# A change to a kernel

A Trainium2 kernel in raw Bass. Each change is traced through the code before it is run; then its result is given, and at the end why.

## The inputs

From the reference program:

~~~python
D_MODEL = 1024
BATCH = 1
SEQ = 1024
DEPTH = 1
CHUNK = 64
Q_BLOCK = 128
NORM_EPS = 1e-6
GDN_HEADS = 4
GDN_HEAD_DIM = 128
GDN_WIDTH = GDN_HEADS * GDN_HEAD_DIM
CONV_WIDTH = 4
MLA_HEADS = 8
MLA_NOPE_DIM = 64
MLA_ROPE_DIM = 32
MLA_V_DIM = 64
MLA_Q_RANK = 256
MLA_KV_RANK = 128
MLA_WIDTH = MLA_HEADS * MLA_V_DIM
ROPE_THETA = 10000.0
MIX_WIDTH = GDN_WIDTH + MLA_WIDTH
D_FF = 4 * D_MODEL
IN_SIZES = (GDN_WIDTH, GDN_WIDTH, GDN_WIDTH, GDN_WIDTH, GDN_HEADS, GDN_HEADS,
            MLA_Q_RANK, MLA_KV_RANK, MLA_ROPE_DIM)
IN_WIDTH = 4 * GDN_WIDTH + 2 * GDN_HEADS + MLA_Q_RANK + MLA_KV_RANK + MLA_ROPE_DIM
CONV_WIDTH_2 = 512
CONV_GROUPS = 8
CONV_TAPS = 3
N_HEADS = 8
HEAD_DIM = 64
ATTN_WIDTH = N_HEADS * HEAD_DIM
D_FF_2 = 4 * D_MODEL
N_MOD = 6
EPS = 1e-6
IN_COLS = 3 * CONV_WIDTH_2 + 3 * ATTN_WIDTH + 2 * D_MODEL
_drawn_inputs = setup_inputs
def setup_inputs(seed=0):
    out = dict(first_inputs(seed))
    for name, value in second_inputs(seed + 1).items():
        if name != "x":
            out[name + "_2"] = value
    return out
def setup_inputs(seed=0):
    import zlib
    import numpy as np
    out = dict(_drawn_inputs(seed))
    spreads = {}
    factors = {'q_norm': 3.555,
     'b_ada_2': 5.437,
     'g_post_mix_2': 4.236,
     'g_pre_mlp_2': 4.196,
     'g_post_mlp_2': 4.137}
    for name, (base, spread) in spreads.items():
        noise = np.random.default_rng([zlib.crc32(name.encode()), seed]).standard_normal(out[name].shape)
        drawn = base * np.exp(spread * noise) if base else spread * noise
        out[name] = __import__('jax').numpy.asarray(drawn.astype(out[name].dtype))
    for name, factor in factors.items():
        out[name] = (out[name] * factor).astype(out[name].dtype)
    return out
~~~

## The kernel

This version passes the check below. Parts that the changes do not touch are left out, as marked.

~~~python
import math
from contextlib import ExitStack
import concourse.bass as bass
import numpy as np
from concourse import mybir
F32 = mybir.dt.float32
F32R = mybir.dt.float32r
I32 = mybir.dt.int32
ALU = mybir.AluOpType
ACT = mybir.ActivationFunctionType
AX_X = mybir.AxisListType.X
P = 128
D = 1024
SEQ = 1024
NT = SEQ // P
KD = D // P
HALF = 512
EPS = 1e-6
D_FF = 4 * D
GDN_HEADS = 4
# ... lines 21 to 37 left out
GDN_PANELS = 3 * GDN_HEADS
# ... lines 39 to 106 left out
LAT_GROUPS = ((0, 0), (1, 0), (0, 1), (1, 1), (2, 0), (2, 1), (3, 0), (3, 1))
LAT_BANKS = (7, 0, 1, 2, 3, 6, 4, 5)
V_BANKS = (4, 5, 7, 0, 1, 2, 3, 6)
def mla_chunk_count(i, n):
    return MLA_CHUNKS * i + n + 1 if i < 2 else (MLA_CHUNKS + 2) * i - 3 + n + 1 + (1 if n >= 2 else 0)
def mla_sum_count(i, half):
    if half == 0:
        return (MLA_CHUNKS + 2) * i + 13 if i < MLA_PAIRS - 1 else (MLA_CHUNKS + 2) * MLA_PAIRS - 1
    return mla_chunk_count(i + 2, 1) + 1 if i < MLA_PAIRS - 2 else (MLA_CHUNKS + 2) * MLA_PAIRS - (2 if i == MLA_PAIRS - 2 else 0)
def lagged(i, before, s, lag, items):
    if s >= lag:
        return i, s - lag
    return None if before is None else (before, items + s - lag)
TWO_PI = 2 * math.pi
TWO_PI_MID = math.floor((TWO_PI - 6.28125) * 2 ** 21) / 2 ** 21
TWO_PI_PARTS = (6.28125, TWO_PI_MID, TWO_PI - 6.28125 - TWO_PI_MID)
ROUND = 1.5 * 2.0 ** 23
PI_BELOW = 3.1415925
C_ID, C_ONES, C_CSUM, C_STRICT, C_CHUNK = 0, 128, 256, 384, 512
LEVELS = (1, 2, 4, 8, 16, 32)
C_LEVEL = 640
C_ID64 = C_LEVEL + CHUNK * len(LEVELS)
C_CSUM64 = C_ID64 + CHUNK
C_KEYCAP = C_CSUM64 + CHUNK
C_FREQ = C_KEYCAP + P
C_SIGN = C_FREQ + 1
C_QUARTER = C_SIGN + 1
C_QUARTER_ANGLE = C_QUARTER + 1
N_CONST = C_QUARTER_ANGLE + 1
V_MIXPRE, V_FFNPRE, V_QN, V_KVN, V_CONV = 0, 8, 16, 18, 19
V_GPREMIX2 = V_CONV + CONV_W * GDN_PANELS
V_GPREMLP2 = V_GPREMIX2 + KD
V_CONV2 = V_GPREMLP2 + KD
N_VEC = V_CONV2 + CONV2_TAPS * (CONV2 // P)
N_BADA = N_MOD * KD
N_VEC2 = N_BADA + KD
def constants():
    c = np.zeros((P, N_CONST), np.float32)
    r, k = np.arange(P)[:, None], np.arange(P)[None, :]
    same = r // CHUNK == k // CHUNK
    c[:, C_ID:C_ID + P] = r == k
    c[:, C_ONES:C_ONES + P] = 1.0
    c[:, C_CSUM:C_CSUM + P] = same & (r <= k)
    c[:, C_STRICT:C_STRICT + P] = same & (k < r)
    c[:, C_CHUNK:C_CHUNK + P] = same
    for n, s in enumerate(LEVELS):
        c[:, C_LEVEL + n * CHUNK:C_LEVEL + (n + 1) * CHUNK] = ((k[:, :CHUNK] // s) % 2 == 1) & (r % CHUNK // s == k[:, :CHUNK] // s - 1)
    c[:, C_KEYCAP:C_KEYCAP + P] = np.where(k < r, 0.0, SB_MASKED)
    c[:, C_ID64:C_ID64 + CHUNK] = r % CHUNK == k[:, :CHUNK]
    c[:, C_CSUM64:C_CSUM64 + CHUNK] = r % CHUNK <= k[:, :CHUNK]
    j = np.arange(ROPE // 2)
    freq = (ROPE_THETA ** (-2.0 * j / ROPE)).astype(np.float32)
    c[:, C_FREQ] = np.tile(freq, 8)
    c[0:2 * ROPE, C_SIGN] = 1.0
    c[2 * ROPE:P, C_SIGN] = np.tile(np.repeat([-1.0, 1.0], ROPE // 2), 2)
    c[0:2 * ROPE, C_QUARTER] = 0.25
    c[0:2 * ROPE, C_QUARTER_ANGLE] = 0.25 * TWO_PI
    return c
class Ring:
    SLOTS = 4
    def __init__(self, sem, total, raws, his, los, after=None):
        self.raw, self.hi, self.lo = raws, his, los
        self.nraw, self.nslab, self.total = len(raws), len(his), total
        self.raw_full = [sem(f"w_raw_full{r}") for r in range(self.SLOTS)]
        self.carrier = sem("wait_carrier")
        self.hi_done, self.split_done, self.used = sem("w_hi_done"), sem("w_split_done"), sem("w_slab_used")
        self.base = after.base + after.total if after else 0
        self.first_raw = min(self.nraw, after.nraw) if after else self.nraw
        self.first_slab = min(self.nslab, after.nslab) if after else self.nslab
        self.fills = after.fills_after if after else [0] * self.SLOTS
        self.fills_after = [self.fills[r] + (len(range(r, total, self.nraw)) if r < self.nraw else 0)
                            for r in range(self.SLOTS)]
    def credit(self, eng):
        eng.sem_inc(self.split_done, self.SLOTS)
        eng.sem_inc(self.used, self.SLOTS)
    def start(self, sp):
        sp.wait_ge(self.split_done, self.SLOTS + self.base)
    def start_split(self, pool):
        pool.wait_ge(self.used, self.SLOTS + self.base)
    def behind(self, n0, j, first, slots):
        return first if isinstance(n0, int) and n0 + j < slots else slots
    def load(self, sp, n0, j, view, src):
        r = j % self.nraw
        sp.wait_ge(self.split_done, n0 + (self.SLOTS + self.base + j - self.behind(n0, j, self.first_raw, self.nraw) + 1))
        sp.sem_inc(self.carrier, 1)
        sp.dma_start(view(self.raw[r]), src).then_inc(self.raw_full[r], 16)
    def split(self, pool, n0, trips, j, width=1024):
        r, s = j % self.nraw, j % self.nslab
        pool.wait_ge(self.raw_full[r], trips * 16 + (self.fills[r] * 16 + 16))
        pool.wait_ge(self.used, n0 + (self.SLOTS + self.base + j - self.behind(n0, j, self.first_slab, self.nslab) + 1))
        pool.sem_inc(self.carrier, 1)
        pool.tensor_scalar(self.hi[s][:, 0:width], self.raw[r][:, 0:width], 1.0, 0.0, ALU.mult, ALU.add)\
            .then_inc(self.hi_done, 1)
        pool.wait_ge(self.hi_done, n0 + (self.base + j + 1))
        pool.tensor_tensor(self.lo[s][:, 0:width], self.raw[r][:, 0:width], self.hi[s][:, 0:width].bitcast(F32),
                           ALU.subtract).then_inc(self.split_done, 1)
    def ready(self, pe, n0, j):
        pe.wait_ge(self.split_done, n0 + (self.SLOTS + self.base + j + 1))
    def panel_done(self, eng, n0, j):
        eng.wait_ge(self.used, n0 + (self.SLOTS + self.base + j + 1))
class Chain:
    def __init__(self, eng, s):
        self.eng, self.s, self.base, self.n = eng, s, 0, 0
    def link(self, ins):
        ins.then_inc(self.s, 1)
        self.n += 1
        self.eng.wait_ge(self.s, self.base + self.n)
    def loop(self, i, per):
        self.start = self.base + self.n
        self.base, self.n, self.per = self.start + i * per, 0, per
    def end(self, trips):
        assert self.n == self.per, (self.n, self.per)
        self.base, self.n = self.start + trips * self.per, 0
def two_blocks(nc, d, out):
    ctx = ExitStack()
    with ctx:
        sems = {}
        def sem(name):
            if name not in sems:
                sems[name] = ctx.enter_context(nc.semaphore(name))
            return sems[name]
        SB0 = 16512
        def sb(name, kb, shape, dt=F32):
            t = nc.alloc_sbuf_tensor_at(name, list(shape), dt, offset=SB0 + int(kb * 1024))
            return t
        consts = sb("consts", 0, [P, N_CONST])
        vec = sb("vec_cols", 6.75, [P, N_VEC])
        vec2 = sb("vec2_cols", 7.25, [P, N_VEC2])
        mod = sb("mod_cols", 7.53125, [P, N_BADA])
        ssq = sb("ssq", 7.75, [P, NT])
        rstd = sb("rstd", 7.78125, [P, NT])
        mean_sq = sb("mean_sq", 7.8125, [P, NT])
        scale2 = sb("scale2_cols", 7.84375, [P, 2 * KD])
        half_neg = sb("minus_half", 7.90625, [P, 64])
        ident = consts[:, C_ID:C_ID + P]
        ones = consts[:, C_ONES:C_ONES + P]
        raws = [sb(f"raw{r}", 9 + 4 * r, [P, 1024]) for r in range(4)]
        slab_hi = [sb(f"slab_hi{s}", 25 + 8 * s, [P, 1024], F32R) for s in range(4)]
        slab_lo = [sb(f"slab_lo{s}", 29 + 8 * s, [P, 1024], F32R) for s in range(4)]
        acc = sb("acc", 57, [P, NT, D])
        act_lo = sb("act_lo", 89, [P, KD, SEQ], F32R)
        act_hi = sb("act_hi", 121, [P, KD, SEQ], F32R)
        resid = sb("resid", 153, [P, NT, D])
        norm_tmp = [sb(f"norm_tmp{i}", 199 + 2 * i, [P, HALF]) for i in range(4)]
        junk = [sb(f"squares_junk{i}", 189 + 4 * i, [P, D]) for i in range(2)]
        junk_relu = sb("squares_junk_relu", 201, [P, D])
        junk_ffn = [sb(f"squares_junk_ffn{i}", 121 + 4 * i, [P, D]) for i in range(2)]
        x_tok = sb("x_tok", 121, [P, NT, D])
        in_hi = sb("in_hi", 57, [P, KD, SEQ], F32R)
        in_lo = sb("in_lo", 89, [P, KD, SEQ], F32R)
        qkv = sb("qkv_feat", 121, [P, GDN_PANELS, SEQ])
        gate = sb("gate_tok", 169, [P, NT, GDN_W])
        lat = sb("lat_tok", 185, [P, NT, TAIL_W + ROPE])
        gate_tanh = [sb(f"gate_tanh{i}", 203 + 2 * i, [P, HALF]) for i in range(2)]
        out_norm_row = sb("out_norm_row", 49, [P, P])
        xpad = sb("conv_in", 199.25, [P, SEQ + CONV_W - 1])
        conv_y = sb("conv_y", 49, [P, SEQ])
        conv_t = sb("conv_tanh", 53, [P, SEQ])
        ss_gdn = sb("ss_gdn", 203.5, [P, NT, GDN_PANELS])
        vec_rows = sb("vec_rows", 185, [P, P])
        vec2_rows = sb("vec2_rows", 185.5, [P, P])
        mix = sb("mix_tok", 57, [P, NT, GDN_W])
        o_f = sb("mla_out_feat", 73, [P, MLA_PAIRS, SEQ])
        cq_f = sb("cq_feat", 89, [P, 2, SEQ])
        ckv_f = sb("ckv_feat", 97, [P, SEQ])
        trig = sb("rope_trig", 21, [P, SEQ])
        v_t = sb("v_tok", 101, [P, NT, MLA_HEADS, V_DIM])
        rope_t = sb("rope_tmp", 117, [P, SEQ])
# ... lines 275 to 284 stand in the diff
        lat_junk = [sb(f"lat_junk{i}", 199.25 + 1.5 * i, [P, Q_RANK + KV_RANK]) for i in range(2)]
        lat_ss = sb("lat_ss", 204.25, [P, 2 * NT])
        lat_ms = sb("lat_ms", 204.3125, [P, 2 * NT])
        lat_rstd = sb("lat_rstd", 204.375, [P, 2 * NT])
        pos_i = sb("pos_i", 53, [P, SEQ], I32)
        ang = sb("rope_ang", 49, [P, SEQ])
        turns = sb("rope_turns", 53, [P, SEQ])
        def small(name, slot):
            return sb(name, 205.5 + 0.125 * slot, [P, NT, GDN_HEADS])
        g_tok = sb("g_by_token", 205.5, [P, 6 * NT, GDN_HEADS])
        g_cum, g_rk, g_eps, g_eg, g_cd, g_cv = [g_tok[:, n * NT:(n + 1) * NT, :] for n in range(6)]
        g_arg, g_exp, g_sp, g_la, g_beta, g_tot, g_ekd, g_bk = [
            small(n, 6 + i) for i, n in enumerate(
                ["g_arg", "g_exp", "g_softplus", "g_log_a", "g_beta", "g_total", "g_exp_tail", "g_beta_rk"])]
        g_blk = sb("g_by_block", 198, [P, 6, NT, GDN_BLOCKS])
        G_CUM, G_KEY, G_EPS, G_EG, G_CD, G_CV = range(6)
        g_u = sb("g_exp_plus_1", 204.5, [P, NT, GDN_HEADS])
        a_log_b = sb("a_log_bc", 207.375, [P, GDN_HEADS])
        dt_b = sb("dt_bias_bc", 207.40625, [P, GDN_HEADS])
        ea_b = sb("exp_a_log", 207.4375, [P, GDN_HEADS])
        def head_tile(name, kb):
            return sb(name, kb, [P, GDN_HEADS, P])
        def tile_pair(name, kb):
            return [head_tile(f"{name}{a}", kb + 2 * a) for a in range(2)]
        def blocks(name, kb):
            return [sb(f"{name}{a}", kb + a, [P, GDN_BLOCKS, CHUNK]) for a in range(2)]
        k_w, v_b, u_s, w_t, k_d, o_i = (tile_pair(n, kb) for n, kb in (
            ("k_w", 25), ("v_b", 29), ("u", 41), ("w_T", 45), ("k_dec", 49), ("o_inter", 53)))
        e_d, a_t, m_s, t_f = ([blocks(f"{n}{x}_", kb + 2 * x) for x in range(2)]
                              for n, kb in (("decay", 89), ("a_T", 93), ("a_level", 97), ("t_inv", 101)))
        t_r = [blocks(f"t_inv_T{x}_", 105 + 2 * x) for x in range(3)]
        y_s, p_t = blocks("level_y", 111), blocks("p_T", 113)
        def t_home(i):
            return (0, 2, 1)[i % 3]
        def t_slot(i, n):
            return (t_home(i), t_home(i - 1) if i else 1)[n % 2]
        state = tile_pair("state", 115)
        v_n = sb("v_new", 119, [P, 2, P])
        s_dec, o_s, o_sq, o_n = (head_tile(n, kb) for n, kb in (
            ("state_dec", 187), ("o_tok", 192), ("o_sq", 194), ("o_normed", 196)))
        e_last = sb("exp_g_last", 204.5, [P, NT, 2, GDN_HEADS])
        o_ss = sb("o_ss", 189, [P, GDN_BLOCKS])
        o_ms = sb("o_ms", 189.03125, [P, GDN_BLOCKS])
        o_rstd = sb("o_rstd", 189.0625, [P, GDN_BLOCKS])
        hid_hi = sb("hid_hi", 185, [P, 2, SEQ], F32R)
        hid_lo = sb("hid_lo", 193, [P, 2, SEQ], F32R)
        relu_t = [sb(f"relu{i}", 201 + 2 * i, [P, HALF]) for i in range(2)]
        relu_sq = sb("relu_sq", 205, [P, HALF])
        mixt_hi = sb("mixt_hi", 89, [P, KD, SEQ], F32R)
        mixt_lo = sb("mixt_lo", 121, [P, KD, SEQ], F32R)
        mix_post_row = sb("mix_post_row", 185, [P, D])
        ffn_post_row = sb("ffn_post_row", 21, [P, D])
        gate_rows = [sb(f"gate_row{i}", 17 + 4 * i, [P, D]) for i in range(2)]
        ada = [sb(f"w_ada{i}", 17 + 4 * i, [P, KD, P]) for i in range(2)]
        cg_t = sb("c_gate", 193, [P, SEQ])
        conv2_y = sb("conv2_y", 197, [P, SEQ])
        vpad = sb("conv2_in", 203, [P, SEQ + CONV2_TAPS - 1])
        y_hi = sb("conv2_out_hi", 57, [P, CONV2_PANELS, SEQ], F32R)
        y_lo = sb("conv2_out_lo", 73, [P, CONV2_PANELS, SEQ], F32R)
        merged = sb("merged_feat", 153, [P, KD, SEQ])
        conv_gate = [sb(f"conv_gate{i}", 185 + 4 * i, [P, SEQ]) for i in range(2)]
        v2 = sb("v2_tok", 185, [P, NT, SB_HEADS, SB_DIM])
        q2 = [sb(f"q2_feat{i}", kb, [P, SEQ]) for i, kb in enumerate((17, 81))]
        k2 = [sb(f"k2_feat{i}", kb, [P, SEQ]) for i, kb in enumerate((21, 85))]
        sb_rest = [sb(f"sb_rest{i}", kb, [P, SEQ]) for i, kb in enumerate((41, 77))]
        sb_w = [sb(f"sb_weights{i}", kb, [P, w]) for i, (kb, w) in enumerate(((73, HALF), (75, HALF), (49, SEQ), (53, SEQ)))]
        sb_at = [sb(f"sb_weights_t{i}", kb, [P, HALF]) for i, kb in enumerate((201, 203, 205, 45))]
        o2 = sb("o2_feat", 57, [P, CONV2_PANELS, SEQ])
        o2_hi = sb("o2_feat_hi", 73, [P, CONV2_PANELS, SEQ], F32R)
        o2_lo = sb("o2_feat_lo", 185, [P, CONV2_PANELS, SEQ], F32R)
        attn_gate = [sb(f"attn_gate{i}", 57 + 4 * i, [P, SEQ]) for i in range(2)]
        attn_part = [sb(f"attn_part{i}", 65 + 4 * i, [P, SEQ]) for i in range(2)]
# ... lines 357 to 363 stand in the diff
        R6 = Ring(sem, 2 * KD, raws, slab_hi, slab_lo, R5)
        R7 = Ring(sem, 4, raws, slab_hi, slab_lo, R6)
        R8 = Ring(sem, SB_HEADS, raws[:2], slab_hi[:2], slab_lo[:2], R7)
        R9 = Ring(sem, 2 * KD, raws, slab_hi, slab_lo, R8)
        R10 = Ring(sem, 16, raws[:2], slab_hi, slab_lo, R9)
        R11 = Ring(sem, 4 * FFN_STEPS, raws[:2], slab_hi, slab_lo, R10)
        MERGE_GATES = ((6, 0), (0, 2))
        MERGE_PROJS = ((2, 4), (4, 6))
        EARLY, LATE = range(NT // 2), range(NT // 2, NT)
        FFN_NORMS = [("ffn_post", 0), ("ffn_post", 1), ("ffn_post", 2), ("n3", 0), ("n3", 1), ("ffn_post", 3), ("n3", 2), ("ffn_post", 4),
                     ("n3", 3), ("ffn_post", 5), ("ffn_post", 6), ("ffn_post", 7), ("n3", 4), ("n3", 5), ("n3", 6), ("n3", 7)]
        NORM_ORDER = [("n1", t) for t in range(NT)]
        for halves in (("mix_post", "n2"), None, ("mix_post2", "n4")):
            NORM_ORDER += [(tag, t) for part in (EARLY, LATE) for tag in halves for t in part] if halves else FFN_NORMS
        NORM_ORDER += [("ffn_post2", t) for t in range(NT)]
        NORM_AT = {key: n for n, key in enumerate(NORM_ORDER)}
        TURNS = {"n1": 0, "mixt": 16, "n2": 24, "n3": 40, "n4": 56}
        SCALES = ["n1", "n2", "n3", "n4"]
        def turn_bank(tag, h, k):
            return 4 * h + k % 4
        SHIFTED = ["n3", "n4"]
        x1_spill = nc.dram_tensor("x1_spill", [NT, P, D], F32, kind="Internal").ap()
        w_in2 = d["w_in_2"][0].rearrange("(k p) n -> p k n", p=P)
        w_pc = d["w_proj_conv_2"][0].rearrange("(k p) n -> p k n", p=P)
        w_pa = d["w_proj_attn_2"][0].rearrange("(k p) n -> p k n", p=P)
        w_out2 = d["w_out_2"][0].rearrange("(k p) n -> p k n", p=P)
        w_up2 = d["w_mlp_in_2"][0].rearrange("(k p) n -> p k n", p=P)
        w_ada = d["w_ada_2"][0].rearrange("(k p) n -> p k n", p=P)
        w_in = d["w_in"][0].rearrange("(k p) n -> p k n", p=P)
        w_out = d["w_out"][0].rearrange("(k p) n -> p k n", p=P)
        w_up = d["w_up"][0].rearrange("(k p) n -> p k n", p=P)
        w_down = d["w_down"][0].rearrange("(s p) n -> s p n", p=P)
        w_down2 = d["w_mlp_out_2"][0].rearrange("(s p) n -> s p n", p=P)
        x_tiles = d["x"][0].rearrange("(t p) d -> t p d", p=P)
        T_COLS = [(GATE_COL, HALF), (TAIL_COL, TAIL_W)]
        def mix_pre_gain(k):
            return vec[:, V_MIXPRE + k:V_MIXPRE + k + 1]
        def half_view(n):
            return lambda raw: raw[:, 0:2 * n].rearrange("p (j n) -> p j n", j=2)
        def panel_view(raw):
            return raw[:, :].rearrange("p (k n) -> p k n", n=P)
        block = ctx.enter_context(nc.Block())
        @block.sync
        def _(sp):
            def x_load(t):
                sp.dma_start(x_tok[:, t, :], x_tiles[t]).then_inc(sem(f"x_in{t}"), 16)
            def token_slab(m):
                (col, n), j = T_COLS[m // 4], m % 4
                R1.load(sp, 0, m, half_view(n), w_in[:, 2 * j:2 * j + 2, col:col + n])
            for t in EARLY:
                x_load(t)
            sp.dma_start(consts[:], d["consts"]).then_inc(sem("consts_in"), 16)
            for name, row, n in (("mix_pre_norm", V_MIXPRE, KD), ("ffn_pre_norm", V_FFNPRE, KD), ("q_norm", V_QN, 2),
                                 ("kv_norm", V_KVN, 1), ("g_pre_mix_2", V_GPREMIX2, KD),
                                 ("g_pre_mlp_2", V_GPREMLP2, KD)):
                sp.dma_start(vec_rows[row:row + n, :], d[name][0].rearrange("(k p) -> k p", p=P))\
                    .then_inc(sem("vec_in"), 16)
            sp.dma_start(vec_rows[V_CONV:V_CONV + CONV_W * GDN_PANELS, :],
                         d["conv_w"][0].rearrange("w (k p) -> (w k) p", p=P)).then_inc(sem("vec_in"), 16)
            sp.dma_start(vec_rows[V_CONV2:N_VEC, :],
                         d["conv_w_2"][0].rearrange("w (k p) -> (w k) p", p=P)).then_inc(sem("vec_in"), 16)
            sp.dma_start(vec2_rows[0:N_BADA, :], d["b_ada_2"][0].rearrange("(k p) -> k p", p=P))\
                .then_inc(sem("vec_in"), 16)
            sp.dma_start(vec2_rows[N_BADA:N_VEC2, :], d["c_2"][0].rearrange("(k p) -> k p", p=P))\
                .then_inc(sem("vec_in"), 16)
            token_slab(0)
            for t in LATE:
                x_load(t)
            for m in range(1, 4):
                token_slab(m)
            sp.dma_start(a_log_b[:], d["a_log"][0].partition_broadcast(P)).then_inc(sem("gdn_vec_in"), 16)
            sp.dma_start(dt_b[:], d["dt_bias"][0].partition_broadcast(P)).then_inc(sem("gdn_vec_in"), 16)
            sp.dma_start(out_norm_row[:], d["gdn_out_norm"][0].partition_broadcast(P)).then_inc(sem("gdn_vec_in"), 16)
# ... lines 437 to 447 stand in the diff
                if i == 1:
                    R2.panel_done(sp, 0, GDN_PANELS - 1)
                    sp.dma_start(w_kv[:], d["w_kv_up"][0]).then_inc(sem("w_kv_in"), 16)
                if i:
                    sp.wait_ge(sem("mla_proj"), mla_chunk_count(i - 1, MLA_CHUNKS - 1))
                for h in range(2):
                    c, r, x = (2 * i + h) * DQK, h * ROPE, 2 * ROPE + h * ROPE
                    parts = ((wq_nope[:, :, h * NOPE:(h + 1) * NOPE], w_q_up[:, :, c:c + NOPE]),
                             (wq_rope[:, :, r:r + ROPE], w_q_up[:, :, c + NOPE:c + DQK]),
                             (wq_rope[:, :, x:x + half], w_q_up[:, :, c + NOPE + half:c + DQK]),
                             (wq_rope[:, :, x + half:x + ROPE], w_q_up[:, :, c + NOPE:c + NOPE + half]),
                             (wk[:, h * NOPE:(h + 1) * NOPE], d["w_kv_up"][0][:, (2 * i + h) * P:(2 * i + h) * P + NOPE]))
                    for dst, src in parts:
                        sp.dma_start(dst, src).then_inc(sem("mla_w_in"), 16)
            def projection_load(ring, w, m):
                c, j = m // 4 % 2, m % 4
                ring.load(sp, 0, m, half_view(HALF), w[:, 2 * j:2 * j + 2, c * HALF:(c + 1) * HALF])
            sp.wait_ge(sem("kk_prod"), 2)
            for m in range(16):
                projection_load(R3, w_out, m)
                if m == 3:
                    sp.wait_ge(sem("gdn_out_done"), NT)
                    for t in range(NT):
                        sp.dma_start(resid[:, t, :], x_tiles[t]).then_inc(sem(f"x_in{t}"), 16)
                    sp.dma_start(mix_post_row[:], d["mix_post_norm"][0].partition_broadcast(P)).then_inc(sem("post_gain_in"), 16)
            def ffn_loads(ring, up, down):
                with sp.Fori(0, FFN_STEPS) as i:
                    for j in range(2):
                        ring.load(sp, 4 * i, j, panel_view, up[:, :, bass.ds((2 * i + j) * P, P)])
                    for j in range(2):
                        ring.load(sp, 4 * i, 2 + j, lambda raw: raw[:, :], down[2 * i + j])
            ffn_loads(R4, w_up, w_down)
            def w2_panel(col, j):
                return w_in2[:, :, bass.ds(col + j * P, P)]
            def conv_loads(i, slabs=range(3)):
                for j in slabs:
                    R5.load(sp, 3 * i, j, panel_view, w2_panel(CONV2_ORDER[j] * CONV2, i))
            conv_loads(0, range(2))
            sp.wait_ge(sem("ada_used"), N_MOD * KD + 2)
            conv_loads(0, range(2, 3))
            with sp.Fori(0, CONV2_PANELS - 1) as i:
                conv_loads(i + 1)
            def merge_loads(ring, gate_col, proj, i, slabs=range(4)):
                for j in slabs:
                    if j < 2:
                        ring.load(sp, 4 * i, j, panel_view, w2_panel(gate_col, 2 * i + j))
                    else:
                        ring.load(sp, 4 * i, j, lambda raw: raw[:, 0:HALF].rearrange("p (k n) -> p k n", n=P),
                                  proj[:, :, bass.ds((2 * i + j - 2) * P, P)])
            sp.wait_ge(sem("resid_done"), 2 * NT)
            merge_loads(R6, IN2_GA, w_pc, 0)
            with sp.Fori(0, KD // 2 - 1) as i:
                merge_loads(R6, IN2_GA, w_pc, i + 1)
            for j in range(4):
                R7.load(sp, 0, j, half_view(HALF), w_in2[:, 2 * j:2 * j + 2, IN2_V:IN2_V + HALF])
            with sp.Fori(0, SB_HEADS // 2) as i:
                R8.load(sp, 2 * i, 0, panel_view, w2_panel(IN2_Q, i))
                R8.load(sp, 2 * i, 1, panel_view, w2_panel(IN2_K, i))
            merge_loads(R9, IN2_GB, w_pa, 0, range(2))
            sp.wait_ge(sem("sb_o_done"), SB_HEADS + 2)
            merge_loads(R9, IN2_GB, w_pa, 0, range(2, 4))
            with sp.Fori(0, KD // 2 - 1) as i:
                merge_loads(R9, IN2_GB, w_pa, i + 1)
            for m in range(16):
                projection_load(R10, w_out2, m)
            ffn_loads(R11, w_up2, w_down2)
            out_tiles = out[0].rearrange("(t p) d -> t p d", p=P)
            for t in range(NT):
                sp.wait_ge(sem("resid_done"), 3 * NT + t + 1)
                sp.dma_start(out_tiles[t], resid[:, t, :]).then_inc(sem("out_stored"), 16)
            sp.wait_ge(sem("out_stored"), NT * 16)
        @block.gpsimd
        def _(pool):
            R1.credit(pool)
            pool.sem_inc(sem("conv_done"), 1)
            pool.sem_inc(sem("conv_in_done"), 2)
            pool.sem_inc(sem("ss_gdn_done"), 2)
            for name, credit in (("proj_read", 1), ("mla_o_done", 1),
                                 ("mla_exp_done", 2)):
                pool.sem_inc(sem(name), credit)
            pool.sem_inc(sem("ffn_hid"), FFN_CREDIT)
            for name, credit in (("kk_prod", 1), ("o_taken", 1), ("o_ss_done", 1), ("ada_used", 2), ("ada_read", 1), ("c2_cg_read", 1), ("c2_v_done", 1), ("c2_y_done", 1),
                                 ("m_gate_read", 2), ("m_done", 2), ("sb_o_done", 2)):
                pool.sem_inc(sem(name), credit)
            pch = Chain(pool, sem("pool_chain"))
            pch.link(pool.memset(half_neg[:], -0.5))
            def norm_rstd(tag, tiles):
                for t in tiles:
                    n, col = NORM_AT[tag, t], slice(t, t + 1)
                    pool.wait_ge(sem("norm_sq_done"), n + 1)
                    pool.tensor_scalar(mean_sq[:, col], ssq[:, col], 1.0 / D, EPS, ALU.mult, ALU.add)\
                        .then_inc(sem("norm_mean_done"), 1)
                    pool.wait_ge(sem("norm_mean_done"), n + 1)
                    pool.tensor_tensor(rstd[:, col], mean_sq[:, col], half_neg[:, 0:1], ALU.pow)\
                        .then_inc(sem("norm_rstd_done"), 1)
            norm_rstd("n1", EARLY)
            for m in range(8):
# ... lines 545 to 551 stand in the diff
            pool.tensor_scalar(lat_ms[:, 0:NT], lat_ss[:, 0:NT], 1.0 / Q_RANK, EPS, ALU.mult, ALU.add)
            pch.link(pool.tensor_scalar(lat_ms[:, NT:], lat_ss[:, NT:], 1.0 / KV_RANK, EPS, ALU.mult, ALU.add))
            pool.tensor_tensor(lat_rstd[:], lat_ms[:], half_neg[:, 0:2 * NT], ALU.pow).then_inc(sem("lat_rstd_done"), 1)
            with pool.Fori(0, GDN_PANELS // 3 - 1) as i:
                for j in range(3):
                    R2.split(pool, 3 * i + 3, i + 1, j)
            pool.wait_ge(sem("ss_gdn_done"), 2 * GDN_HEADS + 3)
            pool.tensor_scalar(g_eps[:], ss_gdn[:, :, 1:1 + GDN_HEADS], EPS * P * P, 4 * EPS * EPS * P * P, ALU.mult, ALU.add)\
                .then_inc(sem("qk_norm_done"), 1)
            pch.link(pool.tensor_scalar(g_rk[:], ss_gdn[:, :, 1 + GDN_HEADS:1 + 2 * GDN_HEADS], 1.0, 4 * EPS,
                                        ALU.mult, ALU.add))
            expo = half_neg[:, 0:NT * GDN_HEADS].rearrange("p (t h) -> p t h", h=GDN_HEADS)
            pool.tensor_tensor(g_rk[:], g_rk[:], expo, ALU.pow).then_inc(sem("qk_norm_done"), 1)
            def each_block(mask):
                return consts[:, mask:mask + CHUNK].unsqueeze(1).broadcast_to([P, GDN_BLOCKS, CHUNK])
            def gdn_levels(i, n):
                for a in range(2):
                    if i or n >= 3:
                        pool.wait_ge(sem("y_prod"), 10 * i + (2 * (n - 3) + a + 1))
                    pool.wait_ge(sem("a_t_done"), 2 * i + a + 1)
                    pool.tensor_tensor(m_s[(n + i) % 2][a][:], a_t[i % 2][a][:], each_block(C_LEVEL + n * CHUNK), ALU.mult)\
                        .then_inc(sem("level_done"), 1)
            def gdn_decayed_state(i, k):
                a, c = k // 2, k % 2
                pool.wait_ge(sem("state_done"), 4 * i + k + 1)
                pool.tensor_tensor(s_dec[:], state[c][:], e_last[:, 2 * i + a, c, :].unsqueeze(2).broadcast_to([P, GDN_HEADS, P]),
                                   ALU.mult).then_inc(sem("s_dec_done"), 1)
            def gdn_out_rstd(i, a):
                pool.wait_ge(sem("o_ss_done"), 2 * i + a + 2)
                pool.sem_inc(sem("wait_carrier"), 1)
                pool.tensor_tensor(o_ms[:], o_ss[:], g_blk[:, G_EPS, 2 * i + a, :], ALU.add).then_inc(sem("o_ms_done"), 1)
                pool.wait_ge(sem("o_ms_done"), 2 * i + a + 1)
                pool.tensor_tensor(o_rstd[:], o_ms[:], half_neg[:, 0:GDN_HEADS], ALU.pow).then_inc(sem("o_rstd_done"), 1)
            def gdn_pair(i):
                last = i == GDN_PAIRS - 1
                if i == 0:
                    gdn_levels(i, 1)
                gdn_levels(i, 2)
                for n in range(1, 5):
                    if i:
                        gdn_decayed_state(i - 1, n - 1)
                    if n >= 2:
                        gdn_levels(i, n + 1)
                    if n == 1:
                        for a in range(2):
                            pool.tensor_tensor(e_d[i % 2][a][:], e_d[i % 2][a][:], each_block(C_CSUM64), ALU.mult)\
                                .then_inc(sem("p_decay_done"), 1)
                    if i and n == 4:
                        gdn_out_rstd(i - 1, 0)
                if i:
                    gdn_out_rstd(i - 1, 1)
                if not last:
                    gdn_levels(i + 1, 1)
            pool.wait_ge(sem("e_last_done"), 2)
            pool.wait_ge(sem("g_scales_done"), 2)
            for i in range(GDN_PAIRS):
                gdn_pair(i)
# ... lines 609 to 619 left out
            def ffn_splits(ring, i, slabs):
                for j in slabs:
                    ring.split(pool, 4 * i, (4 // ring.nraw) * i + j // ring.nraw, j)
            def projection_splits(ring, following, post, pre, first=0):
                for m in range(first, 12):
                    ring.split(pool, 0, m // ring.nraw, m)
                norm_rstd(post, EARLY)
                norm_rstd(pre, EARLY)
                for m in range(12, 16):
                    ring.split(pool, 0, m // ring.nraw, m)
# ... lines 630 to 671 left out
        def _(pe):
# ... lines 673 to 732 left out
            token_chunk(R1, 0, HALF, in_hi, in_lo, late_half, sem("gate_prod"))
            token_chunk(R1, 4, TAIL_W, in_hi, in_lo, lambda t: pe.wait_ge(sem("gate_silu"), t + 1), sem("tail_prod"))
            pe.wait_ge(sem("lat_done"), NT)
            def gdn_panel(i, j):
                p = 3 * i + j
                R2.ready(pe, 3 * i, j)
                pe.wait_ge(sem("conv_in_done"), p + 1)
                b = 2 * j
                panel(R2.hi[j], R2.lo[j], in_hi, in_lo, (b, b + 1), KD, (sem("panel_half"), R2.used))
# ... lines 742 to 747 left out
            with pe.Fori(0, GDN_PANELS // 3 - 1) as i:
# ... lines 749 to 758 left out
            gdn_panel(GDN_PANELS // 3 - 1, 0)
# ... lines 760 to 762 left out
            for j in range(1, 3):
                gdn_panel(GDN_PANELS // 3 - 1, j)
            pe.wait_ge(sem("lat_norm_done"), 1)
            pe.wait_ge(sem("e_last_done"), 2)
            for (kind, h), b in zip(LAT_GROUPS, LAT_BANKS):
                c0, m = ((LAT_CQ, P), (LAT_CQ + P, P), (LAT_CKV, P), (LAT_KR - ROPE, 3 * ROPE))[kind]
                if b == 6:
                    pe.wait_ge(sem("ss_gdn_done"), GDN_PANELS + 2)
                elif b < 6:
                    pe.wait_ge(sem("conv_in_done"), GDN_PANELS + b // 2)
# ... lines 773 to 775 left out
            def mla_project(i, n):
# ... lines 777 to 786 left out
                if n < 4:
                    w = (wq_nope, wq_rope)[n // 2]
                    for k in range(2):
                        mm = pe.matmul(out, w[:, k, :], cq_f[:, k, cols], start=(k == 0), stop=(k == 1))
                else:
                    mm = pe.matmul(out, wk[:], ckv_f[:, cols], start=True, stop=True)
# ... lines 793 to 809 left out
            def mla_turn(i, s):
                pe.wait_ge(sem("mla_exp_done"), SB_ITEMS * i + s + 3)
                for n, g in enumerate(sb_groups(s)):
# ... lines 813 to 818 left out
            def mla_outputs(i, t):
# ... lines 820 to 822 left out
                for b in range(t + 1):
                    for h in range(2):
                        pt = probs_t[sb_groups(2 * t + h)[b // 4] % 4]
# ... lines 826 to 828 left out
            def mla_sums(i, half):
# ... lines 830 to 835 left out
                for t in range(4):
                    for h in range(2):
                        rec = sm_rec[:, h, 4 * half + t:4 * half + t + 1].broadcast_to([P, V_DIM])
# ... lines 839 to 862 left out
            for t, b in enumerate(V_BANKS):
# ... lines 864 to 1151 left out
            def conv_step(i, first):
                for j, free in enumerate(("c2_cg_read", "c2_v_done", "c2_y_done")):
# ... lines 1154 to 1222 left out
            def sb_turn(i, s):
                pe.wait_ge(sem("sb_arg_done"), SB_ITEMS * i + s + 1)
                for n, g in enumerate(sb_turns(s)):
# ... lines 1226 to 1294 left out
        def _(act):
# ... lines 1296 to 1326 left out
            for h, tiles in enumerate((EARLY, LATE)):
# ... lines 1328 to 1336 left out
            for t in range(NT):
                if t < NT - 1:
                    act.wait_ge(sem("gate_prod"), t + 1)
                else:
                    R1.panel_done(act, 0, 3)
# ... lines 1342 to 1344 left out
            for t in range(NT):
                if t < NT - 1:
                    act.wait_ge(sem("tail_prod"), t + 1)
                else:
                    R1.panel_done(act, 0, 7)
# ... lines 1350 to 1367 left out
            def conv_panel(i, j):
# ... lines 1369 to 1374 left out
                R2.panel_done(act, 3 * i, j)
# ... lines 1376 to 1391 left out
            with act.Fori(0, GDN_PANELS // 3 - 1) as i:
# ... lines 1393 to 1404 left out
            conv_panel(GDN_PANELS // 3 - 1, 0)
# ... lines 1406 to 1409 left out
            conv_panel(GDN_PANELS // 3 - 1, 1)
            conv_panel(GDN_PANELS // 3 - 1, 2)
# ... lines 1412 to 1418 left out
            def mla_exp(i, s, before):
# ... lines 1420 to 1424 left out
                act.activation(probs[s % SB_SLOTS][:, 0:n], ps[:, 2 * h:2 * h + 2, :].rearrange("p b n -> p (b n)")[:, 0:n],
                               ACT.Exp, bias=sm_neg[:, h, t:t + 1], scale=scale, accum_out=sm_sum[:, h, t:t + 1])\
                    .then_inc(sem("mla_exp_done"), 1)
            def mla_probs_out(i, s):
                for n, g in enumerate(sb_groups(s)):
# ... lines 1430 to 1433 left out
                    act.copy(probs_t[g % 4][:, 0:w], ps[:, 4 + g % 2, 0:w]).then_inc(sem("mla_pt_done"), 1)
# ... lines 1435 to 1451 left out
            for t, b in enumerate(V_BANKS):
# ... lines 1453 to 1534 left out
            def out_projection(ring, run, post, pre, scale, bias=None):
                def take(half, c, t):
                    if t < 3:
                        act.wait_ge(sem("mixed_prod"), 12 * run + 3 * (2 * half + c) + t + 1)
                    else:
                        ring.panel_done(act, 0, 8 * half + 4 * c + 3)
# ... lines 1541 to 1565 left out
            def ffn_hidden(ring, run, i, q):
# ... lines 1567 to 1569 left out
                else:
                    ring.panel_done(act, 4 * i, j)
# ... lines 1572 to 1623 left out
            with act.Fori(0, CONV2_PANELS) as i:
                R5.panel_done(act, 3 * i, 0)
# ... lines 1626 to 1629 left out
            def merge_gates(ring, run, gates):
                with act.Fori(0, KD // 2) as i:
                    for j in range(2):
                        ring.panel_done(act, 4 * i, j)
# ... lines 1634 to 1637 left out
            for t in range(NT):
                if t < NT - 1:
                    act.wait_ge(sem("v2_prod"), t + 1)
                else:
                    R7.panel_done(act, 0, 3)
# ... lines 1643 to 1645 left out
            def sb_take_projection(i, n):
                j, h = n // 2, n % 2
                if h == 0:
                    act.wait_ge(sem("panel_half"), 2 * i + (GDN_PANELS + j + 1))
                else:
                    R8.panel_done(act, 2 * i, j)
# ... lines 1652 to 1669 left out
            def sb_weights_out(i, s):
                for n, g in enumerate(sb_turns(s)):
# ... lines 1672 to 1706 left out
            act.wait_ge(R9.split_done, R9.SLOTS + R9.base + R9.total)
            for run, gain in enumerate(("g_post_mix_2", "g_post_mlp_2")):
                act.dma_start(gate_rows[run][:], d[gain][0].partition_broadcast(P)).then_inc(sem("post_gain_in"), 16)
            R9.panel_done(act, 0, 2 * KD - 3)
# ... lines 1711 to 1731 left out
        def _(dve):
# ... lines 1733 to 1752 left out
            for h, tiles in enumerate((EARLY, LATE)):
# ... lines 1754 to 1825 left out
            def conv_panel(i, j):
                p = 3 * i + j
                dve.wait_ge(sem("conv_in_done"), p + 3)
                def tap(w):
                    return vec[:, bass.ds(V_CONV + w * GDN_PANELS + p, 1)]
# ... lines 1831 to 1845 left out
            with dve.Fori(0, GDN_PANELS // 3 - 1) as i:
# ... lines 1847 to 1849 left out
                ch.end(GDN_PANELS // 3 - 1)
            dve.wait_ge(sem("cumsum_done"), 2)
            dve.tensor_tensor(g_ekd[:], g_tot[:], g_cum[:], ALU.subtract).then_inc(sem("g_tail_done"), 1)
            for j in range(3):
                conv_panel(GDN_PANELS // 3 - 1, j)
# ... lines 1855 to 1867 left out
            def mla_max(i, s):
# ... lines 1869 to 1873 left out
                ch.link(dve.tensor_reduce(sm_max[:, h, t:t + 1], z[:, 0:n], AX_X, ALU.max))
                dve.tensor_scalar(sm_neg[:, h, t:t + 1], sm_max[:, h, t:t + 1], -scale, None, ALU.mult)\
                    .then_inc(sem("mla_max_done"), 1)
            def mla_rec(i, half):
                dve.wait_ge(sem("mla_exp_done"), SB_ITEMS * i + 8 * half + 8 + 2)
                return dve.reciprocal(sm_rec[:, :, 4 * half:4 * half + 4], sm_sum[:, :, 4 * half:4 * half + 4])
# ... lines 1880 to 2052 left out
            for h, tiles in enumerate((EARLY, LATE)):
# ... lines 2054 to 2071 left out
            def ffn_sums(ring, run, tag, row):
# ... lines 2073 to 2080 left out
                def add(i, g):
# ... lines 2082 to 2084 left out
                    else:
                        ring.panel_done(dve, 4 * i, 3)
# ... lines 2087 to 2146 left out
            def modulation_scales():
                dve.wait_ge(sem("ada_read"), FFN_STEPS + 1)
                ch.link(dve.tensor_tensor(mod[:], mod[:], vec2[:, 0:N_BADA], ALU.add))
                for n, (gain, col) in enumerate(((V_GPREMIX2, KD), (V_GPREMLP2, 4 * KD))):
# ... lines 2151 to 2157 left out
            with dve.Fori(0, CONV2_PANELS) as i:
# ... lines 2159 to 2161 left out
                R5.panel_done(dve, 3 * i, 1)
# ... lines 2163 to 2169 left out
                R5.panel_done(dve, 3 * i, 2)
# ... lines 2171 to 2179 left out
            with dve.Fori(0, KD // 2) as i:
                for j in range(2):
                    R6.panel_done(dve, 4 * i, 2 + j)
# ... lines 2183 to 2218 left out
            def attn_merge(i, j):
                p = 2 * i + j
                R9.panel_done(dve, 4 * i, 2 + j)
# ... lines 2222 to 2236 left out
            R9.panel_done(dve, 0, 2 * KD - 3)
# ... lines 2238 to 2253 left out
            for h, tiles in enumerate((EARLY, LATE)):
# ... lines 2255 to 2257 left out
def kernel(**inputs):
# ... lines 2259 to 2262 left out
    for name, value in list(inputs.items()) + [("consts", constants())]:
# ... lines 2264 to 2270 left out
~~~

## The check

Each version is built for the chip and then run in the instruction-level simulator with its race detector on. The run must end, and the outputs must be finite and agree with the reference within bounds. A version can fail by a data race, a semaphore race, a deadlock, NaN or inf, wrong values, a read of memory that it has not written, or a refusal by the build. The simulator fills memory that was never written with NaN and refuses most reads of bytes that still belong to an earlier tile.

## Change 1, to the kernel above

~~~diff
--- before.py
+++ after.py
@@ -275,10 +275,10 @@
         q_f = [[sb(f"q_feat{x}{h}", kb, [P, SEQ]) for h, kb in enumerate(kbs)] for x, kbs in enumerate(((57, 29), (185, 189)))]
         k_f = [[sb(f"k_feat{x}{h}", kb, [P, SEQ]) for h, kb in enumerate(kbs)] for x, kbs in enumerate(((61, 33), (193, 45)))]
         probs = [sb(f"probs{i}", kb, [P, SEQ]) for i, kb in enumerate((9, 13, 17, 25))]
-        probs_t = [sb(f"probs_t{i}", kb, [P, HALF]) for i, kb in enumerate((41, 43, 199.25, 201.25))]
-        wq_nope = sb("wq_nope", 37, [P, 2, P])
-        wq_rope = sb("wq_rope", 38, [P, 2, P])
-        wk = sb("wk_pair", 39, [P, P])
+        probs_t = [sb(f"probs_t{i}", kb, [P, HALF]) for i, kb in enumerate((37, 39, 199.25, 201.25))]
+        wq_nope = sb("wq_nope", 41, [P, 2, P])
+        wq_rope = sb("wq_rope", 42, [P, 2, P])
+        wk = sb("wk_pair", 43, [P, P])
         w_kv = sb("w_kv_all", 45, [P, 1024])
         sm_max, sm_neg, sm_sum, sm_rec = [sb(n, 40 + 0.0625 * x, [P, 2, NT])
                                           for x, n in enumerate(("sm_max", "sm_neg", "sm_sum", "sm_rec"))]
@@ -357,7 +357,9 @@
         diag = sb("gate_diag", 203, [P, KD, P])
         ps = ctx.enter_context(nc.psum_tensor("ps", [P, 8, HALF], F32))
         R1 = Ring(sem, 8, raws[:3], slab_hi[:3], slab_lo[:3])
-        R2 = Ring(sem, GDN_PANELS, raws[:3], slab_hi[:3], slab_lo[:3], R1)
+        turned_on = (2, 0, 1)
+        R2 = Ring(sem, GDN_PANELS, [raws[r] for r in turned_on], [slab_hi[r] for r in turned_on],
+                  [slab_lo[r] for r in turned_on], R1)
         R3 = Ring(sem, 16, raws, slab_hi, slab_lo, R2)
         R4 = Ring(sem, 4 * FFN_STEPS, raws[:2], slab_hi, slab_lo, R3)
         R5 = Ring(sem, 3 * CONV2_PANELS, raws[:3], slab_hi[:3], slab_lo[:3], R4)
@@ -437,11 +439,10 @@
             sp.dma_start(pos_i[:], d["positions"][0].partition_broadcast(P)).then_inc(sem("pos_in"), 16)
             for m in range(4, 8):
                 token_slab(m)
-            R2.start(sp)
             with sp.Fori(0, GDN_PANELS // 3) as i:
                 for j in range(3):
                     R2.load(sp, 3 * i, j, panel_view, w_in[:, :, bass.ds((3 * i + j) * P, P)])
-            R2.panel_done(sp, 0, GDN_PANELS - 2)
+            R2.panel_done(sp, 0, GDN_PANELS - 3)
             w_q_up = d["w_q_up"][0].rearrange("(k p) n -> p k n", p=P)
             half = ROPE // 2
             for i in range(MLA_PAIRS):
@@ -545,7 +546,6 @@
                 R1.split(pool, 0, m // R1.nraw, m, 2 * T_COLS[m // 4][1])
                 if m == 0:
                     norm_rstd("n1", LATE)
-            R2.start_split(pool)
             for j in range(3):
                 R2.split(pool, 0, 0, j)
             pool.wait_ge(sem("lat_sq_done"), 2 * NT)
~~~

### Trace

1. The diff by hunk.
 - `probs_t[0]` and `probs_t[1]` move from 41 and 43 KiB to 37 and 39. `wq_nope`, `wq_rope` and `wk` move from 37, 38 and 39 to 41, 42 and 43.
 - R2 takes raws, hi slabs and lo slabs in the order (2, 0, 1). Its semaphores `raw_full[r]` are still picked by the ring's own index.
 - SP loses `R2.start(sp)`. The wait before the query weight loads drops from panel `GDN_PANELS - 2` to `GDN_PANELS - 3`.
 - Pool loses `R2.start_split(pool)`.

2. What the removed waits required. R1 has base 0 and total 8, so R2 has base 8. `start` waited `split_done >= 4 + 8 = 12`, meaning all eight R1 splits had finished before any R2 load. `start_split` waited `used >= 12`, meaning all eight R1 slabs had been consumed. What remains is the wait inside `load` and `split`.

3. Raw buffers across the boundary. R1 item m uses raw m % 3, so the last readers are m=5 for raw 2, m=6 for raw 0 and m=7 for raw 1.
 - R2 item 0 writes raws[2]. Its wait is `n0 + (4 + 8 + 0 - 3 + 1)` = 10 at n0 = 0, or six splits (0 to 5). Raw 2 is free.
 - Item 1 waits for 11, so split 6 is done and raw 0 is free. Item 2 waits for 12, so split 7 is done and raw 1 is free.
 - In a middle trip (i=2, j=0, item 6) the wait is 16, or twelve splits: R1's eight and R2's 0 to 3. Item 3 was the last in that buffer.
 - In the last trip (item 11) the wait is 21, so item 8 is split.
 The rotation closes the buffer question, whether n0 is a register or an int, since `first_raw` is 3.

4. Slabs across the boundary. Split 0 of R2 writes slab 2 after `used >= 10`, or six slabs used, and slab 2 was last R1 item 5. Item 1 needs seven (R1 item 6, slab 0), and item 2 needs eight (R1 item 7, slab 1). This matches the rotation. PE reads `R2.hi[j]`, which is the rotated list, so the names agree.

5. Are the completion semaphores rotated as well? `self.raw_full = [sem(f"w_raw_full{r}") for r in range(self.SLOTS)]`, and `sem` returns the same object for the same name. `load` ends `sp.dma_start(view(self.raw[r]), src).then_inc(self.raw_full[r], 16)` with r = j % 3. R2 item 0 therefore fills physical raw 2 but increments `w_raw_full0`; R1 item 6 fills raw 0 and increments that same `w_raw_full0`.

6. Can both be in flight together?
 - R1 item 6 is issued after `split_done >= 4 + 6 - 3 + 1 = 8`, or splits 0 to 3. Its consumer waits `raw_full[0] >= 2*16 + 16 = 48`.
 - R2 item 0 is issued after `split_done >= 10`, or splits 0 to 5. Pool reaches split 6, with its wait for 48, only after split 5.
 - No printed wait holds R2 item 0 until Pool has passed the wait for 48, or until load 6 has landed. Split 5 waits on `w_raw_full2`, not on `w_raw_full0`.
 - So with the semaphore at 32, two DMAs can each add 16 in single steps, and the wait for 48 can be met by a mixture.

7. Does issue from one SP queue save it? The Trainium skill's DMA page says completion is not FIFO per issuing engine, and that two DMAs in flight on one semaphore let a wait pass before the earlier one has fully landed. It asks for one semaphore per in-flight slot. The order is not closed by the queue. Pool could read raw 0 for the last column slabs of the tail while part of it is still arriving.

8. The next two items. R2 item 1 increments `w_raw_full1` after split 6, while R1 item 7 also uses `w_raw_full1` with its wait for 48 in split 7. Load 7 was issued after split 4. The same overlap exists. R2 item 2 waits for split 7; `w_raw_full2` last served R1 item 5, so that one is clean. The removed `R2.start` was the line that ordered the first two: at `split_done >= 12` both waits for 48 had passed.

9. Fill totals: R1 leaves fills [3, 3, 2, 0], and R2 waits for `0*16 + 3*16 + 16 = 64` on index 0. The counts are reachable, so there is no deadlock. Inside R2, item j+3 on an index waits for split j, which follows its wait; the collision is confined to the seam.

10. The query weights at 41 to 43.5 KiB lie in slab_hi[2] (41 to 45). R2 items 9, 10, 11 use physical slabs 2, 0, 1, so item `GDN_PANELS - 3` = 9 is the last user of slab 2. `R2.panel_done(sp, 0, 9)` waits for exactly that. This closes the early load.

11. The moved `probs_t`. Each is [P, 512] fp32, 2 KiB, so `probs_t[0]` covers 37 to 39 and `probs_t[1]` covers 39 to 41. The unchanged statistics sit at `40 + 0.0625 * x`, each 64 bytes per partition, 40 to 40.25. They now lie in columns 256 to 319 of `probs_t[1]`. Before the change 40 was free, since `wk` ended at 39.5.

12. Is the overlap used? `act.copy(probs_t[g % 4][:, 0:w], ps[:, 4 + g % 2, 0:w])` writes up to w columns, and `mla_outputs` indexes groups by `b // 4`, so full groups hold four blocks, 512 columns. The group numbering `sb_groups` is left out, but rotation by `g % 4` reaches index 1. Meanwhile DVE writes `sm_max[:, h, t:t + 1]` and `sm_neg`, and ACT's Exp writes `sm_sum`. Statistics for later turns are live while the copies run, and `mla_rec` reads `sm_sum` only after half the turns. That is a second fault, a race or overwritten sums, in the later MLA phase.

13. R3 after R2: item 0 takes raw 0, last read by R2 item 10, while the ring's own wait covers only item 9. SP first waits `R2.panel_done(sp, 0, GDN_PANELS - 1)` at i == 1, so item 11 is long done. Closed.

14. Weighing. The `w_raw_full0` and `w_raw_full1` waits at the R1 to R2 seam are met early, before any MLA work, and the lack of order is in the structure of the program, independent of timing. The `probs_t[1]` overlap with the softmax statistics comes later and would show as a data race or a refused read of bytes that belong to the other tile. The expected first failure is a semaphore race on `w_raw_full0` where Pool waits for 48.

Verdict before the run: it fails with a semaphore race (chance of passing: 3 in 100).

### Result

The version failed with a semaphore race.

~~~text
SemaphoreRace: Pool (I-913) waits for semaphore $100 w_raw_full0 >= 48, which can be met by SP (I-290) (incremented it to 48) and also by SP (I-309) (incremented it to 64): on hardware the wait may pass after either.
~~~

## Trying a fix

Steps 5 and 6 found this: SP's I-290 is R1's load 6, I-309 R2's load 0, Pool's I-913 split 6's wait for 48 on `w_raw_full0`. Semaphores and fill counts must turn with the buffers; this also mends step 8. Step 11's statistics need bytes of their own.

~~~diff
--- before.py
+++ after.py
@@ -281,5 +281,5 @@
         wk = sb("wk_pair", 43, [P, P])
         w_kv = sb("w_kv_all", 45, [P, 1024])
-        sm_max, sm_neg, sm_sum, sm_rec = [sb(n, 40 + 0.0625 * x, [P, 2, NT])
+        sm_max, sm_neg, sm_sum, sm_rec = [sb(n, 8.5 + 0.0625 * x, [P, 2, NT])
                                           for x, n in enumerate(("sm_max", "sm_neg", "sm_sum", "sm_rec"))]
         lat_junk = [sb(f"lat_junk{i}", 199.25 + 1.5 * i, [P, Q_RANK + KV_RANK]) for i in range(2)]
@@ -361,4 +361,6 @@
         R2 = Ring(sem, GDN_PANELS, [raws[r] for r in turned_on], [slab_hi[r] for r in turned_on],
                   [slab_lo[r] for r in turned_on], R1)
+        R2.raw_full = [R2.raw_full[r] for r in turned_on]
+        R2.fills = [R1.fills_after[r] for r in turned_on]
         R3 = Ring(sem, 16, raws, slab_hi, slab_lo, R2)
         R4 = Ring(sem, 4 * FFN_STEPS, raws[:2], slab_hi, slab_lo, R3)
~~~

R2 item 0 now raises `w_raw_full2` after split 5 passed its wait for 32; items 1 and 2 follow splits 6 and 7 likewise. First waits become 48, 64, 64, and R2's `fills_after` stays [7, 7, 6, 0] by physical buffer, as R3 needs. The statistics take 8.5 to 8.75 KiB, between `half_neg`'s end at 8.15625 and `raws[0]` at 9. The left-out order around the moved MLA tiles is the remaining risk, and a small one. Chance of passing: 88 in 100.

The patched version passed the check.

The run confirms that the two hunks together pass the check; neither was run alone, so the need for the statistics' move rests on the addresses, and the patched version was not run on a chip. The patch cures the fault: R2's fills now arrive on the semaphores of the buffers they write. It adds no wait; both drains stay removed, and the rotation and the earlier weight loads stay. The left-out order around the MLA tiles held under the check.

## Why change 1 failed

An increment that a wait for at least a count did not count is safe when it is ordered after the wait, or after the increments that the wait counted. R2 item 0 had neither order. Before the change `R2.start(sp)` held SP until `split_done` reached 12, when every R1 wait on a `w_raw_full` semaphore had passed.

The second rule is about space: live tiles need bytes of their own, and the printed addresses put `probs_t[1]` over the statistics.

A chip could be harmed too, though that was not run: by the Trainium skill's DMA page, two DMAs in flight on one semaphore can let a wait pass before the earlier has landed, so Pool could split stale bytes of raw 0.

The trace in hindsight. The verdict before the run was right. Steps 5 and 6 decided it, and the message's 48 and 64 match the fills [3, 3, 2, 0] of step 9. Step 8's second overlap on `w_raw_full1` follows from the code, but the message names only `w_raw_full0`. Step 7 misnames the data in raw 0: by `w_in[:, 2 * j:2 * j + 2, col:col + n]` item 6 is the third of the tail's four slabs, and these are cut along the rows of `w_in`, not its columns. Step 12's second fault, `probs_t[1]` at 39 to 41 KiB over the statistics at 40, stands in the printed addresses; the patched version does not have it, since they moved to 8.5. How that overlap would fail was not run, and step 12 rested on the left-out `sb_groups`.

To carry over. When a drain between two rings is removed, check each later increment of a completion semaphore that both rings use: it must be ordered after the earlier wait, or after the increments which that wait counts. Where the buffers are permuted, permuting the semaphores and their fill counts with them lets the waits that free the buffers give that order.
